# A change to a kernel

A Trainium2 kernel in Tile for eight cores. Each change is traced through the code before it is run; then its result is given, and at the end why.

## The inputs

From the reference program:

~~~python
D_MODEL = 1024
BATCH = 1
SEQ = 512
DEPTH = 1
GRID_W = 64
CTX_LEN = 256
D_MIX = D_MODEL
D_FOURIER = D_MIX // 2
FOURIER_GROUPS = 4
FOURIER_GD = D_FOURIER // FOURIER_GROUPS
D_RG = D_MIX - D_FOURIER
RG_HEADS = 8
RG_HD = D_RG // RG_HEADS
D_IN = D_FOURIER + 2 * D_RG
CONV_W = 4
CONV_PAD_LO = 2
CONV_PAD_HI = CONV_W - 1 - CONV_PAD_LO
RG_C = 8.0
N_EXPERTS = 32
TOP_K = 4
D_FF = D_MODEL
SWIGLU_LIMIT = 7.0
SWIGLU_ALPHA = 1.702
MOE_BLOCK = 256
N_MOD = 6
EPS = 1e-6
kernel_name = 'hybrid_fourier_rglru_moe_dit'
_drawn_inputs = setup_float32
def setup_float32(seed: int = 0) -> dict:
    key = jax.random.key(0)
    ks = jax.random.split(key, 32)
    def nrm(k, shape, scale):
        return jax.random.normal(k, shape, jnp.float32) * scale
    u = jax.random.uniform(ks[14], (DEPTH, 2, D_RG), jnp.float32, 0.9, 0.999)
    a0 = u ** (1.0 / RG_C)
    rg_lam = jnp.log(a0) - jnp.log1p(-a0)
    return {
        'x': nrm(ks[0], (BATCH, SEQ, D_MODEL), 1.0),
        'c': nrm(ks[1], (BATCH, D_MODEL), 1.0),
        'ctx': nrm(ks[2], (BATCH, CTX_LEN, D_MODEL), 1.0),
        'c_ctx': nrm(ks[3], (D_MODEL,), 1.0),
        'w_mod': nrm(ks[4], (DEPTH, D_MODEL, N_MOD * D_MODEL), 0.5 * D_MODEL ** -0.5),
        'b_mod': nrm(ks[5], (DEPTH, N_MOD * D_MODEL), 0.02),
        'g_norm_mix': 1.0 + nrm(ks[6], (DEPTH, D_MODEL), 0.02),
        'g_norm_ffn': 1.0 + nrm(ks[7], (DEPTH, D_MODEL), 0.02),
        'w_in': nrm(ks[8], (DEPTH, D_MODEL, D_IN), D_MODEL ** -0.5),
        'w_fourier': nrm(ks[9], (DEPTH, FOURIER_GROUPS, FOURIER_GD, FOURIER_GD), FOURIER_GD ** -0.5),
        'conv_w': nrm(ks[10], (DEPTH, CONV_W, D_RG), CONV_W ** -0.5),
        'conv_b': nrm(ks[11], (DEPTH, D_RG), 0.02),
        'rg_w_a': nrm(ks[12], (DEPTH, 2, RG_HEADS, RG_HD, RG_HD), RG_HD ** -0.5),
        'rg_b_a': nrm(ks[13], (DEPTH, 2, D_RG), 0.02),
        'rg_w_x': nrm(ks[15], (DEPTH, 2, RG_HEADS, RG_HD, RG_HD), RG_HD ** -0.5),
        'rg_b_x': nrm(ks[16], (DEPTH, 2, D_RG), 0.02),
        'rg_lam': rg_lam,
        'g_out_fourier': 1.0 + nrm(ks[17], (DEPTH, D_FOURIER), 0.02),
        'g_out_rg': 1.0 + nrm(ks[18], (DEPTH, D_RG), 0.02),
        'w_out': nrm(ks[19], (DEPTH, D_MIX, D_MODEL), D_MIX ** -0.5),
        'w_router': nrm(ks[20], (DEPTH, D_MODEL, N_EXPERTS), D_MODEL ** -0.5),
        'b_router': nrm(ks[21], (DEPTH, N_EXPERTS), 0.01),
        'w_gate_up': nrm(ks[22], (DEPTH, N_EXPERTS, D_MODEL, 2 * D_FF), D_MODEL ** -0.5),
        'b_gate_up': nrm(ks[23], (DEPTH, N_EXPERTS, 2 * D_FF), 0.01),
        'w_down': nrm(ks[24], (DEPTH, N_EXPERTS, D_FF, D_MODEL), D_FF ** -0.5),
        'b_down': nrm(ks[25], (DEPTH, N_EXPERTS, D_MODEL), 0.01),
        'g_final': 1.0 + nrm(ks[26], (D_MODEL,), 0.02),
    }
def setup_float32(seed=0):
    import zlib
    import numpy as np
    out = dict(_drawn_inputs(seed))
    spreads = {}
    factors = {'g_norm_mix': 5.076,
     'g_norm_ffn': 3.339,
     'rg_b_a': 8.0,
     'rg_b_x': 8.0,
     'g_out_fourier': 6.766,
     'g_out_rg': 7.54,
     'b_router': 21.202,
     'b_gate_up': 22.649,
     'b_down': 64.0,
     'g_final': 7.827}
    for name, (base, spread) in spreads.items():
        noise = np.random.default_rng([zlib.crc32(name.encode()), seed]).standard_normal(out[name].shape)
        drawn = base * np.exp(spread * noise) if base else spread * noise
        out[name] = jnp.asarray(drawn.astype(out[name].dtype))
    for name, factor in factors.items():
        out[name] = (out[name] * factor).astype(out[name].dtype)
    return out
def setup_inputs():
    return {k: jnp.asarray(v).astype(jnp.bfloat16) for k, v in setup_float32(0).items()}
~~~

## The kernel

This version passes the check below. Parts that the changes do not touch are left out, as marked.

~~~python
import numpy as np
import ml_dtypes
import concourse.bass as bass
import concourse.tile as tile
from concourse import mybir
from concourse.dve_ops import TENSOR_MUL_SAT as MULSAT
F32 = mybir.dt.float32
BF = mybir.dt.bfloat16
ACT = mybir.ActivationFunctionType
OP = mybir.AluOpType
AX = mybir.AxisListType
GROUPS = [list(range(8))]
ALL = ("core_a", "core_b", "hbm")
JW = 3 * 512 + 128
EPS = 1e-6
def input_shard_spec():
    return {
        "w_gate_up": (None, ALL, None, None),
        "b_gate_up": (None, ALL, None),
        "w_down": (None, ALL, None, None),
        "conv_w": (None, None, ALL),
        "conv_b": (None, ALL),
# ... lines 23 to 29 left out
def _constants():
# ... lines 31 to 33 left out
    ones = np.ones((128, 128))
    ang = 2 * np.pi * ((p[:, None] * p[None, :]) % 128) / 128
    iota1 = np.tile(np.arange(1, 129)[None, :], (128, 1))
# ... lines 37 to 45 left out
def kernel(tc, ins, outs):
# ... lines 47 to 52 left out
    vpid = nc.vector.partition_id()
    ts = bass.ts
    ds = bass.ds
    import contextlib
    with contextlib.ExitStack() as es:
# ... lines 58 to 61 left out
        ps2 = es.enter_context(tc.psum_pool(name="ps2", bufs=2))
        nosync = mybir.DependencyInfo(mybir.DependencyClass.NoSync, mybir.DependencyReason.DATA)
        def order(second, first):
            tc.add_manual_dep(second.ins, first.ins.name, nosync, reason="activation tables")
        queue = []
        def fetch(out, in_):
            d = nc.sync.dma_start(out=out, in_=in_)
            if queue:
                order(d, queue[-1])
            queue.append(d)
        mix = contextlib.ExitStack()
        mp = mix.enter_context(tc.sbuf_pool(name="mix", bufs=1))
        cg = mp.tile([26, 128], BF, name="cg")
        cs = cpool.tile([128, 768], BF, name="cs")
# ... lines 76 to 78 left out
        wm1 = mp.tile([128, 8, 256], BF, name="wm1", tag="C")
# ... lines 80 to 84 left out
        ident, upper, ones, ccos, csin, iota1 = (cs[:, ts(i, 128)] for i in range(6))
        xt = mp.tile([128, 6, 1024], BF, name="xt", tag="A")
# ... lines 87 to 89 left out
        fetch(out=xt[:, 2:4, :], in_=xl[:, 2:4, :])
        def tables(name, *after):
            t = nc.scalar.preload_act_table_set(name)
            for a in after:
                order(t, a)
            return t
        NLE = "natural_log_exp_and_others"
        def warm(n, rhs, *after):
            pw = ps2.tile([128, 512], F32, name="sm")
            for _ in range(n):
                a = nc.tensor.matmul(pw[:], ones, rhs, start=True, stop=True)
                for b in after:
                    order(a, b)
        eps_t = cpool.tile([128, 1], F32, name="eps_t")
        nc.vector.memset(eps_t[:], EPS)
        def rstd(dst, src):
            a = nc.scalar.activation(dst, src, ACT.Ln, bias=eps_t[0:src.shape[0], :])
            return a, nc.scalar.activation(dst, dst, ACT.Exp, scale=-0.5)
        tables("exp_and_others")
        tiny = cpool.tile([128, 1], F32, name="tiny")
        nc.vector.memset(tiny[:], 1e-30)
        tinf = keep.tile([128, 4, 4, 128], BF, name="tinf")
        nc.gpsimd.memset(tinf[:].rearrange("p a b c -> p (a b c)"), 0.0)
        onesf = cpool.tile([1, 128], F32, name="onesf")
        nc.vector.memset(onesf[:], 1.0)
        wa = mp.tile([128, 128], BF, name="wa")
        wx = mp.tile([128, 128], BF, name="wx")
        nc.gpsimd.memset(wa[:], 0.0)
        nc.gpsimd.memset(wx[:], 0.0)
        pl = mp.tile([128, 516], BF, name="pl")
        pc = mp.tile([128, 260], BF, name="pc")
        nc.gpsimd.memset(pl[:], 0.0)
        nc.gpsimd.memset(pc[:], 0.0)
        uz = mp.tile([128, 128], BF, name="uz")
        nc.gpsimd.memset(uz[:], 0.0)
        iota5 = cpool.tile([128, 512], F32, name="iota5")
        nc.gpsimd.iota(iota5[:], [[1, 512]], base=1, channel_multiplier=0, allow_small_or_imprecise_dtypes=True)
        iotap = cpool.tile([128, 4], F32, name="iotap")
# ... lines 128 to 130 left out
        thr = cpool.tile([1, 4], F32, name="thr")
        nc.gpsimd.iota(thr[:], [[128, 4]], base=0, channel_multiplier=0, allow_small_or_imprecise_dtypes=True)
        identf = cpool.tile([128, 128], F32, name="identf")
        nc.vector.tensor_copy(identf[:], ident)
        warm(6, cs[:, 0:512])
        pt = ps2.tile([128, 26], BF, name="sm")
        nc.tensor.transpose(pt[:], cg[:], ident[0:26, 0:26])
        cgt = mp.tile([128, 26], F32, name="cgt")
        cgo = nc.vector.tensor_copy(cgt[:], pt[:])
        sg = mp.tile([128, 16], F32, name="sg")
        t1 = tables(NLE, nc.scalar.activation(sg[:], cgt[:, 0:16], ACT.Tanh, scale=0.5))
        nc.vector.tensor_scalar(sg[:], sg[:], 0.5, 0.5, OP.mult, OP.add)
        sil = mp.tile([128, 2, 8], BF, name="sil")
        nc.vector.tensor_tensor(sil[:].rearrange("p a k -> p (a k)"), sg[:], cgt[:, 0:16], OP.mult)
        pm = ps2.tile([128, 2, 2], F32, name="sm")
# ... lines 146 to 149 left out
        mod1 = mp.tile([128, 2, 2], F32, name="mod1")
        nc.vector.tensor_tensor(mod1[:], pm[:], cgt[:, 24:26].unsqueeze(2).to_broadcast([128, 2, 2]), OP.add)
        m1 = mp.tile([128, 8, 2, 2], F32, name="m1")
# ... lines 153 to 158 left out
        hold1 = mp.tile([1, 2], BF, name="hold1")
        nc.gpsimd.tensor_copy(hold1[:], mod1[0:1, 0, :])
        win = mp.tile([128, 8, 320], BF, name="win", tag="D")
# ... lines 162 to 166 left out
        prm = mp.tile([8, 2, 64], BF, name="prm")
        fetch(out=prm[0:4, :, :], in_=ins["conv_w"][0].unsqueeze(1).to_broadcast([4, 2, 64]))
        fetch(out=prm[4:5, :, :], in_=ins["conv_b"][0:1, :].unsqueeze(1).to_broadcast([1, 2, 64]))
        for i, nm in enumerate(("rg_b_a", "rg_b_x", "rg_lam")):
            fetch(out=prm[5 + i:6 + i, :, :], in_=ins[nm][0:1, :, :])
        wab = mp.tile([128, 2, 64], BF, name="wab")
        fetch(out=wab[:, 0, :], in_=ins["rg_w_a"][0, :, 0, :, :].rearrange("d i j -> (d i) j"))
        fetch(out=wab[:, 1, :], in_=ins["rg_w_x"][0, :, 0, :, :].rearrange("d i j -> (d i) j"))
        wm2 = mp.tile([128, 8, 512], BF, name="wm2", tag="F")
        fetch(out=wm2[:], in_=wmod[:, :, ds(pid * 512 + 2048, 512)])
        go = mp.tile([20, 128], BF, name="go")
        fetch(out=go[16:20, :],
                          in_=ins["b_mod"][0, ds(pid * 512 + 2048, 512)].rearrange("(k p) -> k p", p=128))
        fetch(out=go[8:16, :], in_=ins["g_norm_ffn"][0, :].rearrange("(k p) -> k p", p=128))
        fetch(out=go[0:4, :], in_=ins["g_out_fourier"][0, :].rearrange("(r c) -> r c", c=128))
        fetch(out=go[4:8, :], in_=ins["g_out_rg"][0, :].rearrange("(r c) -> r c", c=128))
        fetch(out=win[:, :, 256:320], in_=winv[:, :, ds(pid * 64 + 1024, 64)])
        fetch(out=win[:, :, 0:128], in_=winv[:, :, ds((pid // 2) * 128, 128)])
        wf = mp.tile([128, 64], BF, name="wf")
        fetch(out=wf[:], in_=ins["w_fourier"][0, 0, :, :])
        dft = mp.tile([128, 2, 2, 512], BF, name="dft")
        fetch(out=dft[:], in_=dft_d[:, :].rearrange("p (a k n) -> p a k n", a=2, k=2))
        ss = mp.tile([128, 6], F32, name="ss")
        junk = mp.tile([128, 1024], BF, name="junk", tag="junk")
        junk2 = mp.tile([128, 1024], BF, name="junk2", tag="junk2")
        rs = mp.tile([128, 6], F32, name="rs")
        dg = mp.tile([128, 6, 128], BF, name="dg")
        def stats(js, after=(None, None)):
            for j in js:
                if j % 2 == 0:
                    a = nc.scalar.activation(junk[:], xt[:, j, :], ACT.Square, scale=1.0 / 32, accum_out=ss[:, j:j + 1])
                else:
                    a = nc.vector.scalar_tensor_tensor(junk2[:], xt[:, j, :], 1.0 / 1024, xt[:, j, :], OP.mult,
                                                       OP.mult, accum_out=ss[:, j:j + 1])
                if after[j % 2] is not None:
                    order(a, after[j % 2])
                if j % 2 == 1:
                    a, rl = rstd(rs[:, j - 1:j + 1], ss[:, j - 1:j + 1])
                    order(a, t1)
                    for i in (j - 1, j):
                        nc.vector.tensor_scalar(dg[:, i, :], ident, rs[:, i:i + 1], None, OP.mult)
            return rl
        stats(range(4))
        shb = mp.tile([128, 8, 2], BF, name="shb")
        nc.vector.tensor_copy(shb[:], m1[:, 0:4].rearrange("p r c v -> p (r c) v"))
        csc = mp.tile([128, 2, 8], F32, name="csc")
# ... lines 213 to 215 left out
        xh = mp.tile([128, 8, 768], BF, name="xh", tag="B")
        for k in range(8):
            pa = ps.tile([128, 512], F32, name="big")
            for j in range(4):
                nc.tensor.matmul(pa[:, ts(j, 128)], xt[:, j, ts(k, 128)], dg[:, j, :], start=True, stop=True)
            if k % 2 == 0:
                ev = nc.vector.tensor_scalar(xh[:, k, 0:512], pa[:], csc[:, 0, k:k + 1], None, OP.mult)
            else:
                ea = nc.scalar.activation(xh[:, k, 0:512], pa[:], ACT.Copy, scale=csc[:, 0, k:k + 1])
        rl = stats((4, 5), (ea, ev))
        pxr = ps.tile([128, 512], F32, name="big")
        for k in range(8):
            nc.tensor.matmul(pxr[:], win[:, k, 128:256], xh[:, k, 0:512], start=(k == 0), stop=(k == 7))
        pbias = ps2.tile([128, 8], F32, name="sm")
        for k in range(8):
            nc.tensor.matmul(pbias[:, 2:4], win[:, k, 128:256], shb[:, k, :], start=(k == 0), stop=(k == 7))
        biasc = mp.tile([128, 3], F32, name="biasc")
        nc.vector.tensor_copy(biasc[:, 1:3], pbias[:, 2:4])
        def rows8(ap):
            return ap.rearrange("p (i w t) -> p i w t", w=2, t=64)
        src = rows8(pxr[:])
        h0, h1 = slice(0, 64), slice(64, 128)
        d0 = rows8(pl[h0, 2:514])
        nc.scalar.activation(d0[:, :, 0, :], src[h0, :, 0, :], ACT.Identity, bias=biasc[h0, 1:2])
        nc.vector.tensor_scalar(d0[:, :, 1, ::-1], src[h0, :, 1, :], biasc[h0, 1:2], None, OP.add)
        d1 = rows8(pl[h1, 1:513][:, ::-1])
        pla = nc.scalar.activation(d1[:, :, 0, :], src[h1, :, 0, :], ACT.Identity, bias=biasc[h1, 1:2])
        plv = nc.vector.tensor_scalar(d1[:, :, 1, ::-1], src[h1, :, 1, :], biasc[h1, 1:2], None, OP.add)
        for k in range(0, 8, 2):
            pb = ps.tile([128, 2, 256], F32, name="big")
# ... lines 246 to 249 left out
            if k < 6:
                order(nc.vector.tensor_tensor(xh[:, k:k + 2, 512:768], pb[:],
                                              csc[:, 1, k:k + 2].unsqueeze(2).to_broadcast([128, 2, 256]), OP.mult), plv)
            else:
                for i in range(2):
                    ca = nc.scalar.activation(xh[:, k + i, 512:768], pb[:, i, :], ACT.Copy, scale=csc[:, 1, k + i:k + i + 1])
                    order(ca, pla)
        pxc = ps.tile([128, 512], F32, name="big")
        for k in range(8):
            nc.tensor.matmul(pxc[:, 0:256], win[:, k, 128:256], xh[:, k, 512:768], start=(k == 0), stop=(k == 7))
        pp = ps2.tile([128, 8], BF, name="sm")
        nc.tensor.transpose(pp[:], prm[:].rearrange("p a b -> p (a b)"), ident[0:8, 0:8])
        pt8 = mp.tile([128, 8], F32, name="pt8")
# ... lines 263 to 265 left out
        cdg = mp.tile([128, 4, 128], BF, name="cdg")
# ... lines 267 to 272 left out
        hb = mp.tile([128, 2], F32, name="hb")
        nc.vector.tensor_scalar(hb[:], pt8[:, 5:7], 0.5, None, OP.mult)
        lam = pt8[:, 7:8]
        sp = mp.tile([128, 3], F32, name="sp")
        order(nc.scalar.activation(sp[:, 0:1], lam, ACT.Abs), t1)
        nc.scalar.activation(sp[:, 0:1], sp[:, 0:1], ACT.Exp, scale=-1.0)
        t2 = tables("gelu_apprx_tanh_and_others", nc.scalar.activation(sp[:, 1:2], sp[:, 0:1], ACT.Ln, bias=1.0), rl, ca)
        nc.vector.tensor_scalar(sp[:, 2:3], lam, -1.0, 0.0, OP.mult, OP.max)
        spx = mp.tile([128, 3], F32, name="spx")
        nc.vector.tensor_tensor(spx[:, 0:1], sp[:, 1:2], sp[:, 2:3], OP.add)
# ... lines 283 to 285 left out
        wo = [wpool.tile([128, 4, 1024], BF, name="wo", tag="w%d" % (4 + q)) for q in range(2)]
        wov = ins["w_out"][0].rearrange("(k p) n -> p k n", p=128)
        for q in (1, 0):
            fetch(out=wo[q][:], in_=wov[:, ts(q, 4), :])
        xo = mp.tile([64, 1024], BF, name="xo")
        xov = ins["x"][0].rearrange("(m t) d -> m t d", m=4)
        fetch(out=xo[:], in_=xov[:, ds(pid * 16, 16), :])
        wr = mp.tile([128, 8, 32], BF, name="wr")
        fetch(out=wr[:], in_=ins["w_router"][0].rearrange("(k p) e -> p k e", p=128))
        rowf = mp.tile([2, 512], BF, name="rowf")
        fetch(out=rowf[:], in_=ins["g_final"][:].rearrange("(c d) -> c d", c=2))
        rbr = mp.tile([1, 32], BF, name="rbr")
        fetch(out=rbr[:], in_=ins["b_router"][0:1, :])
        bdn = keep.tile([32, 1024], BF, name="bdn")
        fetch(out=bdn[:], in_=ins["b_down"][0, :, :])
        bgu = mp.tile([64, 128], BF, name="bgu")
        fetch(out=bgu[:], in_=ins["b_gate_up"][0].rearrange("e (c f) -> (e c) f", f=128))
        wgu_t, wd_t = [[None] * 4 for _ in range(4)], [[None] * 2 for _ in range(4)]
        def load(lo, hi, hold=None, copy=nc.scalar.copy):
            for j in range(lo, hi):
                e, c = divmod(j, 6)
                tag = "w%d" % (j % 12)
                pool = wpool if j % 12 < 10 else mo
                t = pool.tile([128, 8, 2, 256], BF, name="w", tag=tag)
                if hold is not None:
                    copy(t[0:1, 0, :, 0:1], hold.unsqueeze(1).to_broadcast([1, 2, 1]))
                if c < 4:
                    src = ins["w_gate_up"][0, e].rearrange("(k p) (h n) -> p k h n", p=128, h=2)
                    for h in range(2):
                        fetch(out=t[:, :, h, :], in_=src[:, :, h, ts(c, 256)])
                    wgu_t[e][c] = t
                else:
                    src = ins["w_down"][0, e].rearrange("(k p) n -> p k n", p=128)
                    if e < 3:
                        fetch(out=t[:].rearrange("p k h n -> p k (h n)"), in_=src[:, :, ts(c - 4, 512)])
                    else:
                        for h in range(2):
                            fetch(out=t[:, :, h, :], in_=src[:, :, ds(512 * h + 256 * (c - 4), 256)])
                    wd_t[e][c - 4] = t
        load(0, 3)
        nc.vector.tensor_scalar(pc[h0, 2:258], pxc[h0, 0:256], biasc[h0, 2:3], None, OP.add)
        nc.scalar.activation(pc[h1, 1:257][:, ::-1], pxc[h1, 0:256], ACT.Identity, bias=biasc[h1, 2:3])
        pcv = ps.tile([128, 512], F32, name="big")
        for k in range(4):
            nc.tensor.matmul(pcv[:], cdg[:, k, :], pl[:, k:k + 512], start=(k == 0), stop=(k == 3))
        pcc = ps.tile([128, 512], F32, name="big")
        for k in range(4):
            nc.tensor.matmul(pcc[:, 0:256], cdg[:, k, :], pc[:, k:k + 256], start=(k == 0), stop=(k == 3))
        xc = mp.tile([128, 768], BF, name="xc")
        xcv = nc.vector.tensor_scalar(xc[:, 0:512], pcv[:], pt8[:, 4:5], None, OP.add)
        nc.scalar.activation(xc[:, 512:768], pcc[:, 0:256], ACT.Identity, bias=pt8[:, 4:5])
        recA = mp.tile([128, 4, 768], F32, name="recA", tag="A")
        th, ti, w_, s1_ = (recA[:, i, :] for i in range(4))
        last_tanh = []
        for wt, dst, col in ((wa, th, 0), (wx, ti, 1)):
            for off, n in ((0, 512), (512, 256)):
                pz = ps.tile([128, 512], F32, name="big")
                lastmm = nc.tensor.matmul(pz[:, 0:n], wt[:], xc[:, off:off + n], start=True, stop=True)
                a = nc.scalar.activation(dst[:, off:off + n], pz[:, 0:n], ACT.Tanh, bias=hb[:, col:col + 1], scale=0.5)
                order(a, t2)
                last_tanh.append(a)
        pgb = ps2.tile([1, 64], F32, name="sm")
        for k in range(8):
            order(nc.tensor.matmul(pgb[:], shb[:, k, 0:1], win[:, k, 256:320], start=(k == 0), stop=(k == 7)), lastmm)
        grb = mp.tile([1, 64], BF, name="grb")
        order(nc.vector.tensor_copy(grb[:], pgb[:]), xcv)
        pg = ps.tile([128, 512], F32, name="big")
        for j in range(4):
            for k in range(8):
                nc.tensor.matmul(pg[:, ts(j, 64)], xh[:, k, ts(j, 128)], win[:, k, 256:320], start=(k == 0), stop=False)
            nc.tensor.matmul(pg[:, ts(j, 64)], ones[0:1, :], grb[:], start=False, stop=True)
        gg = mp.tile([128, 256], F32, name="gg")
        ag = nc.scalar.activation(gg[:], pg[:, 0:256], ACT.Gelu_apprx_tanh)
        order(ag, t2)
        pab = ps2.tile([128, 128], F32, name="sm")
        order(nc.tensor.matmul(pab[:, 0:64], ccos, wf[:], start=True, stop=True), lastmm)
        order(nc.tensor.matmul(pab[:, 64:128], csin, wf[:], start=True, stop=True), lastmm)
        ab = mp.tile([128, 128], BF, name="ab")
        order(nc.vector.tensor_scalar(ab[:], pab[:], 1.0 / 256, None, OP.mult), xcv)
        pgo = ps2.tile([128, 20], BF, name="sm")
        order(nc.tensor.transpose(pgo[:], go[:], ident[0:20, 0:20]), lastmm)
        got = mp.tile([128, 20], F32, name="got")
        order(nc.vector.tensor_copy(got[:], pgo[:]), xcv)
        pm2 = ps2.tile([128, 4], F32, name="sm")
# ... lines 370 to 373 left out
        mod2 = mp.tile([128, 4], F32, name="mod2")
        nc.vector.tensor_tensor(mod2[:], pm2[:], got[:, 16:20], OP.add)
        m2 = mp.tile([128, 8, 4], F32, name="m2")
# ... lines 377 to 381 left out
        pbf = ps2.tile([128, 1], F32, name="sm")
# ... lines 383 to 385 left out
        pu = ps.tile([128, 512], F32, name="big")
        for k in range(8):
            nc.tensor.matmul(pu[:], win[:, k, 0:128], xh[:, k, 0:512], start=(k == 0), stop=(k == 7))
        dgf = mp.tile([128, 4, 128], BF, name="dgf")
        dgf2 = mp.tile([128, 4, 128], BF, name="dgf2")
        recB = mp.tile([128, 2304], F32, name="recB", tag="B")
        dr, sw, hc = (recB[:, a:b] for a, b in ((0, 768), (768, 1536), (1536, 1792)))
        av = mp.tile([128, 768], F32, name="av")[:]
# ... lines 394 to 398 left out
        ut = mp.tile([128, 512], BF, name="ut", tag="ut")
        nc.vector.tensor_scalar(ut[:], pu[:], biasc[:, 0:1], None, OP.add)
        ue = mp.tile([128, 2, 256], BF, name="ue")
# ... lines 402 to 409 left out
        hl = mp.tile([128, 512], BF, name="hl")
        nc.vector.tensor_tensor_scan(hc, av[:, 512:768], dr[:, 512:768], 0.0, OP.mult, OP.add)
        f3 = nc.vector.tensor_tensor_scan(hl[:], av[:, 0:512], dr[:, 0:512], hc[:, 255:256], OP.mult, OP.add)
        idh = mp.tile([128, 64], BF, name="idh")
        nc.gpsimd.tensor_scalar(idh[0:64, :], ident[0:64, 0:64], 0.5, None, OP.mult)
        fi = nc.gpsimd.tensor_scalar(idh[64:128, :], ident[64:128, 64:128], 0.5, None, OP.mult)
        self_ = mp.tile([2, 2, 64], BF, name="self")
        nc.gpsimd.tensor_copy(self_[:], ident[0:2, 0:2].unsqueeze(2).to_broadcast([2, 2, 64]))
        pairm = keep.tile([128, 2, 64], F32, name="pairm")
# ... lines 419 to 421 left out
        scT_ = mp.tile([128, 8], F32, name="scT")
# ... lines 423 to 425 left out
        shh = mp.tile([128, 2, 8], BF, name="shh")
        nc.gpsimd.tensor_copy(shh[:, 0, :], shT)
        nc.gpsimd.tensor_tensor(shh[:, 1, :], shT, shh[:, 0, :], OP.subtract)
        pP = ps.tile([128, 4, 128], F32, name="big")
# ... lines 430 to 435 left out
        P = mp.tile([128, 4, 64], BF, name="P")
        nc.scalar.copy(P[:], pP[:, :, 0:64])
        pF = ps.tile([128, 4, 64], F32, name="big")
        for j in range(4):
# ... lines 440 to 443 left out
        Z = mp.tile([128, 4, 128], BF, name="Z")
        nc.scalar.copy(Z[:, :, 0:64], pF[:])
        pR = [ps.tile([128, 4, 64], F32, name="big") for _ in range(2)]
        hr = mp.tile([128, 256], BF, name="hr")
        hs_ = rows8(hl[:])
        hrv = hr[:].rearrange("p (i t) -> p i t", t=64)
        nc.vector.tensor_copy(hrv[h0, :, ::-1], hs_[h0, :, 1, :])
        nc.scalar.copy(hrv[h1, :, ::-1], hs_[h1, ::-1, 1, :])
        for j in range(4):
            for w in range(2):
# ... lines 454 to 459 left out
        zs = mp.tile([128, 4, 64], F32, name="zs")
# ... lines 461 to 463 left out
        cat = mp.tile([64, 8, 128], BF, name="cat")
# ... lines 465 to 469 left out
        pcr = ps2.tile([1, 32], F32, name="sm")
# ... lines 471 to 474 left out
        crow = mp.tile([1, 32], F32, name="crow")
        nc.scalar.copy(crow[:], pcr[:])
        pcb = ps2.tile([64, 32], F32, name="sm")
        nc.tensor.matmul(pcb[:], onesf[:, 0:64], crow[:], start=True, stop=True)
        rcst = mp.tile([64, 32], F32, name="rcst")
# ... lines 480 to 482 left out
        pbg = ps2.tile([128, 64], BF, name="sm")
        nc.tensor.transpose(pbg[:], bgu[:], ident[0:64, 0:64])
        bgut = keep.tile([128, 4, 16], F32, name="bgut")
        nc.vector.tensor_copy(bgut[:], pbg[:].rearrange("p (e c) -> p e c", e=4))
        bsg = keep.tile([128, 4, 8], F32, name="bsg")
        nc.vector.tensor_scalar(bsg[:], bgut[:, :, 0:8], 1.702, None, OP.mult)
        bup = keep.tile([128, 4, 8], F32, name="bup")
        nc.vector.tensor_scalar(bup[:], bgut[:, :, 8:16], 7.0, None, OP.add)
        pxo = ps.tile([128, 8, 64], F32, name="big")
        for k in range(8):
            nc.tensor.matmul(pxo[:, k, :], xo[:, ts(k, 128)], ident[0:64, 0:64], start=True, stop=True)
        x1T = keep.tile([128, 8, 64], F32, name="x1T")
        order(nc.scalar.copy(x1T[:], pxo[:]), zc)
        px1 = [ps.tile([128, 4, 64], F32, name="big") for _ in range(2)]
        warm(7, cs[:, 0:512], lastR)
        sq = mp.tile([64, 2], F32, name="sq")
        jk = mp.tile([64, 8, 64], BF, name="jk", tag="junk")
        jk2 = mp.tile([64, 8, 64], BF, name="jk2", tag="junk2")
# ... lines 501 to 505 left out
        cat2 = mp.tile([64, 2, 8, 64], BF, name="cat2")
        pct = ps.tile([128, 8, 64], BF, name="big")
        ct = mp.tile([128, 8, 64], BF, name="ct")
# ... lines 509 to 521 left out
        ha = keep.tile([128, 4, 1088], BF, name="ha")
        hg = keep.tile([64, 1088], BF, name="hg")
        sqx = mp.tile([128, 8, 64], BF, name="sqx")
        xs = mp.tile([128, 8, 64], F32, name="xs")
        xsh = mp.tile([128, 8, 64], BF, name="xsh")
        for b in range(2):
# ... lines 528 to 533 left out
            if b == 0:
                nc.scalar.copy(xsh[:, ks, :], xs[:, ks, :])
            else:
                nc.vector.tensor_copy(xsh[:, ks, :], xs[:, ks, :])
        pst = ps.tile([128, 2, 64], F32, name="big")
        for k in range(8):
            nc.tensor.matmul(pst[:, 0, :], ones, sqx[:, k, :], start=(k == 0), stop=(k == 7))
        for k in range(8):
            nc.tensor.matmul(pst[0:64, 1, 0:1], sqx[:, k, :], ones[:, 0:1], start=(k == 0), stop=(k == 7))
        sb = mp.tile([128, 64], F32, name="sb")
        sc_ = mp.tile([64, 1], F32, name="sc_")
# ... lines 545 to 548 left out
        plg = ps2.tile([64, 32], F32, name="sm")
        for k in range(8):
            nc.tensor.matmul(plg[:], xsh[:, k, :], wr[:, k, :], start=(k == 0), stop=(k == 7))
        lg = mp.tile([64, 32], F32, name="lg")
        nc.vector.scalar_tensor_tensor(lg[:], plg[:], sc_[:], rcst[:], OP.mult, OP.add)
        hT = mp.tile([128, 8, 64], BF, name="hT")
        phg = ps.tile([64, 8, 128], BF, name="big")
        hcp = []
        for eng, ks in ((nc.vector, slice(0, 3)), (nc.gpsimd, slice(3, 8))):
# ... lines 558 to 560 left out
            for k in range(ks.start, ks.stop):
                lt = nc.tensor.transpose(phg[:, k, :], hT[:, k, :], ident)
            a = nc.scalar.copy(hg[:, ks.start * 128:ks.stop * 128], phg[:, ks, :])
            hcp.append(a)
        top = mp.tile([64, 8], F32, name="top")
        nc.vector.max(top[:], lg[:])
        msk = mp.tile([64, 32], F32, name="msk")
        nmx = mp.tile([64, 1], F32, name="nmx")
        nc.vector.tensor_scalar(nmx[:], top[:, 0:1], -1.0, None, OP.mult)
        ex = mp.tile([64, 32], F32, name="ex")
        t4 = tables("sigmoid_and_others", nc.scalar.activation(ex[:], lg[:], ACT.Exp, bias=nmx[:]), *hcp)
        nc.vector.tensor_scalar(msk[:], lg[:], top[:, 3:4], None, OP.is_ge)
        gsum = mp.tile([64, 1], F32, name="gsum")
# ... lines 574 to 577 left out
        nc.vector.tensor_tensor(hg[:, 1056:1088], lg[:], hg[:, 1024:1056], OP.subtract)
        with tc.collective(replica_groups=GROUPS, shared_outs=[ha[:]], sems=1) as cc:
            (recv,) = cc.sems
            inc = cc.remote_dma_broadcast_einops(
                ha[:], hg[:], remote_sem=recv, repeat="R (m q) d -> S (R q) m d", sizes={"q": 16})
            cc.wait_inc(recv, inc, acquire=[ha[:]])
        hold3 = keep.tile([1, 2], BF, name="hold3")
        nc.gpsimd.tensor_copy(hold3[:], hg[0:1, 1022:1024])
        load(4, 5, hold3[0:1, 0:1], nc.gpsimd.tensor_copy)
        gtf = keep.tile([128, 512], F32, name="gtf")
        gfin = keep.tile([128, 512], BF, name="gfin")
        pb_ = ps.tile([128, 512], F32, name="big")
        for c, d_ in enumerate((dgf, dgf2)):
            for k in range(4):
                nc.gpsimd.tensor_scalar(d_[:, k, :], ident, m2t[:, 24 + 4 * c + k:25 + 4 * c + k], None, OP.mult)
            order(nc.tensor.matmul(pb_[ts(c, 64), :], ones[:, 0:64], d_[:].rearrange("p a b -> p (a b)"),
                                   start=True, stop=True), lt)
        order(nc.scalar.copy(gtf[:], pb_[:]), hcp[-1])
        pb_ = ps.tile([128, 512], F32, name="big")
        order(nc.tensor.matmul(pb_[:], self_[:].rearrange("p c t -> p (c t)"), rowf[:], start=True, stop=True), lt)
        order(nc.scalar.copy(gfin[:], pb_[:]), hcp[-1])
        x1c = keep.tile([128, 512], F32, name="x1c")
        gbt = keep.tile([32, 64], BF, name="gbt")
        warm(9, cs[:, 0:512], lt)
        mix.close()
        ffn = contextlib.ExitStack()
        mo = ffn.enter_context(tc.sbuf_pool(name="moe", bufs=1))
        mo2 = ffn.enter_context(tc.sbuf_pool(name="moe2", bufs=2))
        mo3 = ffn.enter_context(tc.sbuf_pool(name="moe3", bufs=3))
        info = mo.tile([128, 512 + JW], BF, name="info")
        nc.gpsimd.memset(info[:, 512:1024], 0.0)
        info3 = mo.tile([128, 512], BF, name="info3")
        nc.gpsimd.memset(info3[:], 0.0)
        act3 = mo.tile([128, 8, 512], BF, name="act3")
        ci = mo.tile([1, 16], mybir.dt.int32, name="ci")
        nc.gpsimd.memset(ci[:], 0)
        oT = mo.tile([128, 512 + 8 * JW], BF, name="oT", tag="oT")
        (nc.gpsimd.memset(oT[:, 512:].rearrange("p (k j) -> p k j", k=8)[:, :, 0:512], 0.0))
        nc.gpsimd.memset(act3[:].rearrange("p a b -> p (a b)"), 0.0)
        load(5, 6)
        load(9, 24)
        gm = mo.tile([128, 4, 4], F32, name="gm")
        nc.vector.tensor_tensor(gm[:], ha[:, :, ds(vpid * 4 + 1024, 4)], ha[:, :, ds(vpid * 4 + 1056, 4)], OP.add)
        mk = mo.tile([128, 4, 4], BF, name="mk")
        nc.vector.tensor_scalar(mk[:], gm[:], 0.0, None, OP.is_gt)
        pcnt = ps2.tile([1, 4], F32, name="sm")
        for m in range(4):
            nc.tensor.matmul(pcnt[:], ones[:, 0:1], mk[:, m, :], start=(m == 0), stop=(m == 3))
        ppos = ps2.tile([128, 4, 4], F32, name="sm")
        nc.tensor.matmul(ppos[:], upper, mk[:], start=True, stop=False)
        for m in range(3):
            lp = nc.tensor.matmul(ppos[:, m + 1:4, :], ones, mk[:, m:m + 1, :].to_broadcast([128, 3 - m, 4]),
                             start=False, stop=(m == 2))
        warm(6, ha[:, 0, 0:512], lp)
        cnt = mo.tile([1, 4], F32, name="cnt")
        nc.vector.tensor_copy(cnt[:], pcnt[:])
        nc.vector.tensor_scalar(ci[:, 0:4], cnt[:], 1.0, None, OP.max)
        nc.vector.tensor_tensor_scan(ci[:, 4:7][:, ::-1], onesf[:, 0:3], cnt[:, 0:3][:, ::-1], 0.0, OP.mult, OP.add)
        tot = mo.tile([1, 1], F32, name="tot")
        nc.vector.tensor_copy(tot[:], ci[:, 4:5])
        cols = mo.tile([1, 8], F32, name="cols")
        nc.vector.tensor_scalar(cols[:, 0:4], thr[:], tot[:], 511.0, OP.is_lt, OP.mult)
        nc.vector.tensor_scalar(cols[:, 4:8], thr[:], cnt[:, 3:4], 511.0, OP.is_lt, OP.mult)
        nc.vector.tensor_scalar(ci[:, 8:16], cols[:], 1.0, None, OP.add)
        pmk = mo.tile([128, 4, 4], F32, name="pmk")
        xop = nc.vector.scalar_tensor_tensor(pmk[:], ppos[:], 1.0, mk[:], OP.add, OP.mult)
        nc.vector.tensor_copy(tinf[:, :, :, 2], ha[:, :, ds(vpid * 4 + 1024, 4)])
        nc.vector.tensor_copy(tinf[:, :, :, 3], ha[:, :, ds(vpid * 4 + 1056, 4)])
        ET = mybir.EngineType
        regs = {}
        for eng, et in ((nc.tensor, ET.PE), (nc.vector, ET.DVE), (nc.scalar, ET.Activation)):
            _, vals = nc.values_load_multi_w_load_instructions(
                ci[0:1, 0:16], engines=[et], min_val=0, max_val=2048,
                skip_runtime_bounds_check_because="counts of selected tokens: N in 1..512, offsets in 0..2048")
            for e in range(4):
                eng.move_shape([eng.shape_register(e)], [[(1, vals[e])]])
            regs[et] = vals
        for i in range(1, 4):
            nc.tensor.move_shape([nc.tensor.shape_register(3 + i)], [[(1, regs[ET.PE][8 + i])]])
            nc.tensor.move_shape([nc.tensor.shape_register(6 + i)], [[(1, regs[ET.PE][12 + i])]])
            nc.scalar.move_shape([nc.scalar.shape_register(18 + i)], [[(1, regs[ET.Activation][12 + i])]])
        def shp(eng, e, ap):
            return ap.shape_from_register(eng.shape_register(e))
        last_sig = []
        big_ = 3.0e38
        s7 = float(7.0 / (1.0 + np.exp(-1.702 * 7.0)))
        def slot_info(off, st, info=info):
            pin = ps2.tile([128, 4], BF, name="sm")
            nc.tensor.transpose(pin[:], info[0:4, ds(off + (512 if info is not info3 else 0), 128)], ident[0:4, 0:4])
            sl = mo2.tile([128, 2], F32, name="sl")
            iv = mo2.tile([128, 4], F32, name="iv")
            nc.vector.tensor_copy(iv[:], pin[:])
            nc.vector.scalar_tensor_tensor(sl[:, 0:1], iv[:, 1:2], 128.0, iv[:, 0:1], OP.mult, OP.add)
            nc.vector.tensor_tensor(sl[:, 1:2], iv[:, 2:3], iv[:, 3:4], OP.add)
            nc.vector.tensor_scalar(sl[:, 0:1], sl[:, 0:1], -127.0, None, OP.add)
            nc.vector.tensor_scalar(st, iota5[:], sl[:, 0:1], sl[:, 1:2], OP.is_equal, OP.mult)
        def slot_rows(off, o, hh, n):
            po = ps.tile([128, 4, 128], BF, name="big")
            for i, k in enumerate((2 * hh, 2 * hh + 1, 4 + 2 * hh, 5 + 2 * hh)):
                nc.tensor.transpose(po[:, i, :], oT[:, ds(off + (512 + k * JW), 128)], ident)
            if n % 2 == 0:
                nc.scalar.copy(o, po[:])
            else:
                nc.vector.tensor_copy(o, po[:])
        def overflow(yov):
            total = nc.values_load(ci[0:1, 4:5], min_val=0, max_val=1536,
                                   skip_runtime_bounds_check_because="three experts have at most 3 * 512 tokens")
            with tc.If(total > 512):
                zero = mo3.tile([128, 128], BF, name="zero", tag="sgm")
                nc.vector.memset(zero[:], 0.0)
                def zeros(n):
                    return zero[:].unsqueeze(1).to_broadcast([128, n // 128, 128])
                vt = regs[ET.Activation][4]
                nc.scalar.move_shape([nc.scalar.shape_register(16)], [[(1, 128), (0, 2)]])
                for k in range(8):
# ... lines 693 to 699 left out
                sto = mo3.tile([128, 512], BF, name="sto", tag="gt")
                oso = mo.tile([128, 1024], BF, name="oso", tag="act")
                with tc.For_i(4, (total + 127) // 128, 1) as i:
# ... lines 703 to 705 left out
                    for m in range(4):
                        for hh in range(2):
                            py = ps.tile([128, 512], F32, name="big")
                            nc.tensor.matmul(py[:], sto[:, ts(m, 128)], oso[:, ts(hh, 512)], start=True, stop=True)
                            nc.vector.tensor_tensor(yov[:, m, ts(hh, 512)], yov[:, m, ts(hh, 512)], py[:], OP.add)
        IW, OW = (512 + JW) // 512, (512 + 8 * JW) // 512
        xes = [None] * 4
        acts = [None] * 4
        def gather(e):
            S = mo.tile([128, 4, 512], BF, name="S", tag="S")
            for m in range(4):
                if e == 0:
                    nc.vector.tensor_scalar(shp(nc.vector, e, S[:, m, :]), shp(nc.vector, e, iota5[:]),
                                            pmk[:, m, e:e + 1], None, OP.is_equal)
                else:
                    nc.gpsimd.tensor_scalar(S[:, m, :], iota5[:], pmk[:, m, e:e + 1], None, OP.is_equal)
            xe = mo.tile([128, 8, 512], BF, name="xe", tag="xe")
            xes[e] = xe
            for k in range(8):
                px = ps.tile([128, 512], F32, name="big")
                for m in range(4):
                    nc.tensor.matmul(shp(nc.tensor, e, px[:]), ha[:, m, ts(k, 128)], shp(nc.tensor, e, S[:, m, :]),
                                     start=(m == 0), stop=(m == 3))
                if k % 2 == 0:
                    nc.scalar.activation(shp(nc.scalar, e, xe[:, k, :]), shp(nc.scalar, e, px[:]), ACT.Copy)
                else:
                    nc.vector.tensor_copy(shp(nc.vector, e, xe[:, k, :]), shp(nc.vector, e, px[:]))
            if e < 3:
                nc.scalar.move_shape([nc.scalar.shape_register(17)], [[(1, nvs[e]), (voffs[e] + 512, 2)]])
                nc.scalar.move_shape([nc.scalar.shape_register(18)], [[(1, nvs[e]), (0, 2)]])
            pinf = ps.tile([128, 512], F32, name="big")
            for m in range(4):
                nc.tensor.matmul(shp(nc.tensor, e, pinf[:]), tinf[:, m, e, :], shp(nc.tensor, e, S[:, m, :]),
                                 start=(m == 0), stop=(m == 3))
            if e == 3:
                nc.scalar.activation(shp(nc.scalar, e, info3[:]), shp(nc.scalar, e, pinf[:]), ACT.Copy)
                return
            nc.scalar.activation(shp(nc.scalar, 17, info[:, 0:IW * 512]),
                                 shp(nc.scalar, 18, pinf[:].unsqueeze(1).to_broadcast([128, IW, 512])), ACT.Copy)
        def gate_up(e):
            act = act3 if e == 3 else mo.tile([128, 8, 512], BF, name="act", tag="act")
            acts[e] = act
            xe = xes[e]
            for mm in range(8):
                pgu = []
                for half in range(2):
                    pz = ps.tile([128, 512], F32, name="big")
# ... lines 753 to 756 left out
                sgm = mo3.tile([128, 512], BF, name="sgm")
                a = nc.scalar.activation(shp(nc.scalar, e, sgm[:]), shp(nc.scalar, e, pgu[0][:]), ACT.Sigmoid,
                                         bias=bsg[:, e, mm:mm + 1], scale=1.702)
                if e == 0:
                    order(a, t4)
                last_sig[:] = [a]
                gt = mo3.tile([128, 512], BF, name="gt")
                rl_ = mo3.tile([128, 512], F32, name="rl_")
                if mm % 2 == 0:
                    nc.scalar.activation(shp(nc.scalar, e, gt[:]), shp(nc.scalar, e, pgu[0][:]), ACT.Identity,
                                         bias=bgut[:, e, mm:mm + 1])
                    nc.vector.tensor_scalar(shp(nc.vector, e, rl_[:]), shp(nc.vector, e, pgu[1][:]),
                                            bup[:, e, mm:mm + 1], 0.0, OP.add, OP.max)
                else:
                    nc.vector.tensor_scalar(shp(nc.vector, e, gt[:]), shp(nc.vector, e, pgu[0][:]),
                                            bgut[:, e, mm:mm + 1], None, OP.add)
                    nc.scalar.activation(shp(nc.scalar, e, rl_[:]), shp(nc.scalar, e, pgu[1][:]), ACT.Relu,
                                         bias=bup[:, e, mm:mm + 1])
                u1 = mo3.tile([128, 512], BF, name="u1")
                nc.vector.tensor_scalar(shp(nc.vector, e, u1[:]), shp(nc.vector, e, rl_[:]),
# ... lines 777 to 779 left out
                t_ = mo3.tile([128, 512], BF, name="t_")
# ... lines 781 to 783 left out
            product(e, 7, *prev)
        def product(e, mm, t_, u1):
            nc.vector.custom_op(MULSAT, out=shp(nc.vector, e, acts[e][:, mm, :]), in0=shp(nc.vector, e, t_[:]),
                                in1=shp(nc.vector, e, u1[:]), s0=big_, s1=-big_)
        def down(e, ks):
            nc.scalar.move_shape([nc.scalar.shape_register(16)], [[(1, nvs[e]), (0, 2)]])
            for k in ks:
                nc.scalar.move_shape([nc.scalar.shape_register(8 + k)], [[(1, nvs[e]), (voffs[e] + (512 + k * JW), 2)]])
                pd = ps.tile([128, 512], F32, name="big")
                for f in range(8):
                    nc.tensor.matmul(shp(nc.tensor, e, pd[:]), wd_t[e][k // 4][:, f, (k % 4) // 2, ts(k % 2, 128)],
                                     shp(nc.tensor, e, acts[e][:, f, :]), start=(f == 0), stop=(f == 7))
                nc.scalar.activation(shp(nc.scalar, 8 + k, oT[:, 0:OW * 512]),
                                     shp(nc.scalar, 16, pd[:].unsqueeze(1).to_broadcast([128, OW, 512])), ACT.Copy)
        nvs = regs[ET.Activation][0:4]
        voffs = list(regs[ET.Activation][5:7]) + [0]
        def own_tokens():
            px = ps.tile([128, 4, 128], F32, name="big")
            for k in range(8):
                nc.tensor.transpose(px[ts(k // 4, 64), k % 4, :], x1T[:, k, :], identf[:])
            pgt = ps2.tile([32, 64], BF, name="sm")
            nc.tensor.transpose(pgt[:], hg[:, 1024:1056], ident[0:64, 0:64])
            nc.vector.tensor_copy(gbt[:], pgt[:])
            pbd = ps.tile([128, 512], F32, name="big")
            for c in range(2):
                nc.tensor.matmul(pbd[ts(c, 64), :], gbt[:], bdn[:, ts(c, 512)], start=True, stop=True)
            nc.vector.tensor_tensor(x1c[:], pbd[:], gtf[:], OP.mult)
            nc.vector.tensor_tensor(x1c[:], x1c[:], px[:].rearrange("p a b -> p (a b)"), OP.add)
# ... lines 812 to 818 left out
        yov = wpool.tile([128, 4, 1024], BF, name="yov", tag="w0")
        sts = mo.tile([128, 4, 512], BF, name="sts", tag="S")
        osl = mo.tile([128, 2, 4, 512], BF, name="osl", tag="act")
        for i in range(4):
            slot_info(128 * i, sts[:, i, :])
        for hh in range(2):
            for i in range(4):
                slot_rows(128 * i, osl[:, hh, i, :], hh, i)
            for m in range(4):
                py = ps.tile([128, 512], F32, name="big")
# ... lines 829 to 833 left out
                if m % 2 == 0:
                    nc.vector.tensor_copy(yov[:, m, ts(hh, 512)], py[:])
                else:
                    nc.scalar.copy(yov[:, m, ts(hh, 512)], py[:])
        overflow(yov)
        sts = mo.tile([128, 4, 512], BF, name="sts", tag="S")
# ... lines 840 to 842 left out
        yrs = [wpool.tile([128, 8, 256], BF, name="yr", tag="w%d" % (1 + hh)) for hh in range(2)]
        osl = mo.tile([128, 2, 4, 512], BF, name="osl", tag="xe")
        yaccs = mo.tile([128, 2, 2, 4, 256], BF, name="yaccs", tag="act")
        t5 = tables(NLE, *last_sig)
        def some(eng, r, i, ap):
            return shp(eng, r + i, ap) if i > 0 else ap
        for hh in range(2):
            wd = wd_t[3][hh][:].rearrange("p k h n -> p k (h n)")
            for i in range(4):
                pd = ps.tile([128, 512], F32, name="big")
# ... lines 853 to 857 left out
            for m in range(4):
                py = ps.tile([128, 512], F32, name="big")
# ... lines 860 to 870 left out
        x2 = wpool.tile([128, 512], F32, name="x2", tag="w3")
        xg = wpool.tile([128, 512], F32, name="xg", tag="w4")
        s2 = mo.tile([128, 4], F32, name="s2")
        jk4 = mo3.tile([128, 256], BF, name="jk4", tag="sgm")
        pn = ps2.tile([128, 1], F32, name="sm")
        for hh in range(2):
            hs = ts(hh, 256)
            pf = ps.tile([128, 256], F32, name="big")
# ... lines 879 to 887 left out
        fos = [mo3.tile([128, 256], BF, name="fo", tag=t) for t in ("gt", "u1")]
        fas = [wpool.tile([128, 2, 4, 256], BF, name="fa", tag="w%d" % (5 + hh)) for hh in range(2)]
# ... lines 890 to 902 left out
~~~

## The check

Each version is built for the chip and then run in the instruction-level simulator with its race detector on. The run must end, and the outputs must be finite and agree with the reference within bounds. A version can fail by a data race, a semaphore race, a deadlock, NaN or inf, wrong values, a read of memory that it has not written, or a refusal by the build. The simulator fills memory that was never written with NaN and refuses most reads of bytes that still belong to an earlier tile. Tile gives a tile its slot at its first write; tiles of one tag take their slots in the order in which the code first writes them, while other ready work may be reordered; a deadlock over slots is found when the kernel is built. The race detector takes semaphore waits and drains, with what follows from them, as order. Queue order serves between TensorE's matmuls and transposes, except in the row-tile case below; on another engine it does not order a compute instruction's write after an earlier compute instruction's read, whatever the distance. It also counts as data races, when nothing orders them, two engines on one PSUM bank and 32-partition quadrant, reads included; two matmuls from different row tiles of one tiling mode into one bank and quadrant; and two Pool instructions in which different Q7 cores both read or both write the same 16 partitions, the cores being counted from each operand's start partition. A wait on an engine's compute instruction covers its earlier compute instructions. Most reads of SBUF or PSUM bytes last written under another tensor's name are refused, padding included.

## Change 1, to the kernel above

~~~diff
--- before.py
+++ after.py
@@ -301,7 +301,11 @@
         bgu = mp.tile([64, 128], BF, name="bgu")
         fetch(out=bgu[:], in_=ins["b_gate_up"][0].rearrange("e (c f) -> (e c) f", f=128))
         wgu_t, wd_t = [[None] * 4 for _ in range(4)], [[None] * 2 for _ in range(4)]
-        def load(lo, hi, hold=None, copy=nc.scalar.copy):
+        def expert(w, e, where):
+            if where is None:
+                return w[0, e]
+            return w[0, ds(where[e - 2], 1)].rearrange("o d n -> (o d) n")
+        def load(lo, hi, hold=None, copy=nc.scalar.copy, where=None):
             for j in range(lo, hi):
                 e, c = divmod(j, 6)
                 tag = "w%d" % (j % 12)
@@ -310,12 +314,12 @@
                 if hold is not None:
                     copy(t[0:1, 0, :, 0:1], hold.unsqueeze(1).to_broadcast([1, 2, 1]))
                 if c < 4:
-                    src = ins["w_gate_up"][0, e].rearrange("(k p) (h n) -> p k h n", p=128, h=2)
+                    src = expert(ins["w_gate_up"], e, where).rearrange("(k p) (h n) -> p k h n", p=128, h=2)
                     for h in range(2):
                         fetch(out=t[:, :, h, :], in_=src[:, :, h, ts(c, 256)])
                     wgu_t[e][c] = t
                 else:
-                    src = ins["w_down"][0, e].rearrange("(k p) n -> p k n", p=128)
+                    src = expert(ins["w_down"], e, where).rearrange("(k p) n -> p k n", p=128)
                     if e < 3:
                         fetch(out=t[:].rearrange("p k h n -> p k (h n)"), in_=src[:, :, ts(c - 4, 512)])
                     else:
@@ -615,22 +619,26 @@
         (nc.gpsimd.memset(oT[:, 512:].rearrange("p (k j) -> p k j", k=8)[:, :, 0:512], 0.0))
         nc.gpsimd.memset(act3[:].rearrange("p a b -> p (a b)"), 0.0)
         load(5, 6)
-        load(9, 24)
+        load(9, 12)
         gm = mo.tile([128, 4, 4], F32, name="gm")
         nc.vector.tensor_tensor(gm[:], ha[:, :, ds(vpid * 4 + 1024, 4)], ha[:, :, ds(vpid * 4 + 1056, 4)], OP.add)
         mk = mo.tile([128, 4, 4], BF, name="mk")
         nc.vector.tensor_scalar(mk[:], gm[:], 0.0, None, OP.is_gt)
-        pcnt = ps2.tile([1, 4], F32, name="sm")
+        pcnt = ps2.tile([128, 4], F32, name="sm")
         for m in range(4):
-            nc.tensor.matmul(pcnt[:], ones[:, 0:1], mk[:, m, :], start=(m == 0), stop=(m == 3))
+            nc.tensor.matmul(pcnt[:], ones, mk[:, m, :], start=(m == 0), stop=(m == 3))
         ppos = ps2.tile([128, 4, 4], F32, name="sm")
         nc.tensor.matmul(ppos[:], upper, mk[:], start=True, stop=False)
         for m in range(3):
             lp = nc.tensor.matmul(ppos[:, m + 1:4, :], ones, mk[:, m:m + 1, :].to_broadcast([128, 3 - m, 4]),
                              start=False, stop=(m == 2))
         warm(6, ha[:, 0, 0:512], lp)
+        cb = mo.tile([128, 4], F32, name="cb")
+        nc.vector.tensor_copy(cb[:], pcnt[:])
         cnt = mo.tile([1, 4], F32, name="cnt")
-        nc.vector.tensor_copy(cnt[:], pcnt[:])
+        nc.vector.tensor_copy(cnt[:], cb[0:1, :])
+        nc.vector.tensor_tensor(cnt[:, 2:3], cb[0:1, 2:3], cb[0:1, 3:4], OP.max)
+        nc.vector.tensor_tensor(cnt[:, 3:4], cb[0:1, 2:3], cb[0:1, 3:4], OP.min)
         nc.vector.tensor_scalar(ci[:, 0:4], cnt[:], 1.0, None, OP.max)
         nc.vector.tensor_tensor_scan(ci[:, 4:7][:, ::-1], onesf[:, 0:3], cnt[:, 0:3][:, ::-1], 0.0, OP.mult, OP.add)
         tot = mo.tile([1, 1], F32, name="tot")
@@ -639,11 +647,39 @@
         nc.vector.tensor_scalar(cols[:, 0:4], thr[:], tot[:], 511.0, OP.is_lt, OP.mult)
         nc.vector.tensor_scalar(cols[:, 4:8], thr[:], cnt[:, 3:4], 511.0, OP.is_lt, OP.mult)
         nc.vector.tensor_scalar(ci[:, 8:16], cols[:], 1.0, None, OP.add)
-        pmk = mo.tile([128, 4, 4], F32, name="pmk")
-        xop = nc.vector.scalar_tensor_tensor(pmk[:], ppos[:], 1.0, mk[:], OP.add, OP.mult)
-        nc.vector.tensor_copy(tinf[:, :, :, 2], ha[:, :, ds(vpid * 4 + 1024, 4)])
-        nc.vector.tensor_copy(tinf[:, :, :, 3], ha[:, :, ds(vpid * 4 + 1056, 4)])
+        pmk = mo.tile([128, 3, 4, 4], F32, name="pmk")
+        nc.vector.scalar_tensor_tensor(pmk[:, 0], ppos[:], 1.0, mk[:], OP.add, OP.mult)
+        nc.vector.tensor_copy(pmk[:, 1], ha[:, :, ds(vpid * 4 + 1024, 4)])
+        nc.vector.tensor_copy(pmk[:, 2], ha[:, :, ds(vpid * 4 + 1056, 4)])
+        flag = mo.tile([128, 2], F32, name="flag")
+        nc.gpsimd.tensor_tensor(flag[:, 0:1], cb[:, 3:4], cb[:, 2:3], OP.is_gt)
+        nc.gpsimd.tensor_scalar(flag[:, 1:2], flag[:, 0:1], -1.0, 1.0, OP.mult, OP.add)
+        which = mo.tile([1, 2], mybir.dt.int32, name="which")
+        nc.gpsimd.tensor_scalar(which[:, 0:1], flag[0:1, 0:1], 2.0, None, OP.add)
+        nc.gpsimd.tensor_scalar(which[:, 1:2], flag[0:1, 1:2], 2.0, None, OP.add)
+        def exchanged(dst, src, shape, name):
+            for i in range(2):
+                a, b = (mo.tile(shape, F32, name=name + str(2 * i + j)) for j in range(2))
+                nc.gpsimd.tensor_scalar(a[:], src[i], flag[:, 1:2], None, OP.mult)
+                nc.gpsimd.tensor_scalar(b[:], src[1 - i], flag[:, 0:1], None, OP.mult)
+                nc.gpsimd.tensor_tensor(dst[i], a[:], b[:], OP.add)
+        pms = mo.tile([128, 2, 3, 4], F32, name="pms")
+        exchanged([pms[:, i] for i in range(2)], [pmk[:, :, :, 2 + i] for i in range(2)], [128, 3, 4], "xp")
+        for v in range(2):
+            nc.gpsimd.tensor_copy(tinf[:, :, 0:2, 2 + v], pmk[:, 1 + v, :, 0:2])
+            nc.gpsimd.tensor_copy(tinf[:, :, 2:4, 2 + v], pms[:, :, 1 + v, :].rearrange("p e m -> p m e"))
+        bgs = mo.tile([128, 2, 16], F32, name="bgs")
+        exchanged([bgs[:, i] for i in range(2)], [bgut[:, 2 + i] for i in range(2)], [128, 16], "xb")
+        nc.gpsimd.tensor_copy(bgut[:, 2:4], bgs[:])
+        nc.gpsimd.tensor_scalar(bsg[:, 2:4], bgs[:, :, 0:8], 1.702, None, OP.mult)
+        nc.gpsimd.tensor_scalar(bup[:, 2:4], bgs[:, :, 8:16], 7.0, None, OP.add)
+        def position(e, m):
+            return pmk[:, 0, m, e:e + 1] if e < 2 else pms[:, e - 2, 0, m:m + 1]
         ET = mybir.EngineType
+        _, wv = nc.values_load_multi_w_load_instructions(
+            which[0:1, 0:2], engines=[ET.SP], min_val=2, max_val=3,
+            skip_runtime_bounds_check_because="2 + (0 or 1)")
+        load(12, 24, where=wv)
         regs = {}
         for eng, et in ((nc.tensor, ET.PE), (nc.vector, ET.DVE), (nc.scalar, ET.Activation)):
             _, vals = nc.values_load_multi_w_load_instructions(
@@ -716,9 +752,9 @@
             for m in range(4):
                 if e == 0:
                     nc.vector.tensor_scalar(shp(nc.vector, e, S[:, m, :]), shp(nc.vector, e, iota5[:]),
-                                            pmk[:, m, e:e + 1], None, OP.is_equal)
+                                            position(e, m), None, OP.is_equal)
                 else:
-                    nc.gpsimd.tensor_scalar(S[:, m, :], iota5[:], pmk[:, m, e:e + 1], None, OP.is_equal)
+                    nc.gpsimd.tensor_scalar(S[:, m, :], iota5[:], position(e, m), None, OP.is_equal)
             xe = mo.tile([128, 8, 512], BF, name="xe", tag="xe")
             xes[e] = xe
             for k in range(8):
~~~

### Trace

1. Hunks in order.
 - `load` gains `where`, and `expert(w, e, where)` picks a static or a register-indexed expert.
 - `load(9, 24)` becomes `load(9, 12)`, with `load(12, 24, where=wv)` later; pool tags w0 to w11 are unchanged.
 - `pcnt` grows from [1,4] to [128,4] in ps2 (tag "sm"). `cb` [128,4] is new. `cnt[2]` and `cnt[3]` become the max and min.
 - `pmk` becomes [128,3,4,4] (position, gate high, gate low). New tiles: `flag`, `which`, `pms`, `bgs`, `xp0..3`, `xb0..3`. Columns 2 and 3 of `tinf` and experts 2 and 3 of `bgut`, `bsg` and `bup` are rewritten by Pool.
 - An SP register load of `which` is added. `gather` takes its scalars from `position(e, m)`.

2. `pcnt`: `nc.tensor.matmul(pcnt[:], ones, mk[:, m, :], ...)`. `ones` is [128,128] and `mk[:, m, :]` is [128,4], so the output is 128 x 4 fp32, 16 bytes of one bank. start is at m=0 and stop at m=3. Every partition holds the same four counts. Does the third "sm" tile, `pw` of `warm(6, ...)`, wait on something behind it? It needs `pcnt` released, whose only reader is the `cb` copy on Vector. That copy waits for the four matmuls, not for the warm ones. No cycle.

3. Counts. With n2=40, n3=70: `cnt` is copied as (n0,n1,40,70), then `OP.max` and `OP.min` on `cb[0:1, ...]` give (n0,n1,70,40). The sources are `cb`, not `cnt`, so the overwrite of column 2 does not spoil column 3. The reversed scan gives ci[6]=70, ci[5]=n1+70, ci[4]=n0+n1+70. `voffs` = (ci[5], ci[6], 0) still packs slots 0, 1 and 2. The total stays at most 1536, the bound in `overflow`. `thr` against `cnt[:, 3:4]` now sees 40, slot 3's count.

4. Do flag and index agree with that order? `flag[:, 0:1]` is n3 > n2, here 1; `flag[:, 1:2]` = 1*(-1)+1 = 0. `which` = (2+1, 2+0) = (3, 2). Slot 2 fetches expert 3 with 70 tokens, slot 3 fetches expert 2 with 40. For n2 >= n3 the flag is 0 and `which` = (2, 3); a tie leaves the order alone and max equals min. Count and selection agree in all cases.

5. `exchanged`, first call. i=0: a = src[0]*flag1, b = src[1]*flag0, dst[0] = a+b. i=1: the sources swap roles. With flag0=1, dst[0]=src[1] and dst[1]=src[0]. The names are xp0, xp1 for i=0 and xp2, xp3 for i=1, so no tag is shared; xb likewise. Shapes: `pmk[:, :, :, 2 + i]` is [128,3,4], as are a, b and `pms[:, i]`. Second call: `bgut[:, 2 + i]` is [128,16], into `bgs[:, i]`. Factors are exactly 0 or 1 and sources are written and finite, so no rounding or NaN appears. Gate halves come from bf16 `ha`, pass through fp32, and return to bf16 `tinf` exactly.

6. `tinf` layout is (m, e, column), as `tinf[:, m, e, :]` in `gather` uses it. `pmk[:, 1 + v, :, 0:2]` is (m,e) [128,4,2]. `pms[:, :, 1 + v, :]` is (e,m) [128,2,4], rearranged to (m,e). Both halves match. Column 2 gets v=0, high; column 3 gets v=1, low, as before.

7. Positions. `position(1, m)` is `pmk[:, 0, m, 1:2]`; `position(3, m)` is `pms[:, 1, 0, m:m + 1]`, expert 2's position when swapped. Each is a [128,1] fp32 scalar. Positions are counted within each expert's own mask column, so moving the column is enough.

8. Biases. `bgs` is computed from the old `bgut[:, 2:4]`, then copied back; `bsg` and `bup` are rebuilt with 1.702 and 7.0, the earlier constants. Could `gate_up(2)` see old values? `bgut`, `bsg` and `bup` are tiles, and the write precedes those reads in code, so the dependency tracking puts waits there. `b_down` enters through `gbt` and `bdn` by global expert number and needs no exchange.

9. Pool legality. The Trainium skill's PSUM page bars GpSimd from PSUM. Inputs here are `cb`, `pmk`, `flag`, `bgut`, `bgs`, `pms` and the tiles a and b of `exchanged`, all SBUF; `ppos` is read only by Vector. Each operand starts at partition 0, so core k stays on partitions 16k to 16k+15, and `flag[0:1, ...]` is core 0's own. No cross-core conflict. A Pool `tensor_tensor` with `OP.is_gt` is new; the Trainium skill lists no restriction on that comparison, though it does not show it either. This remains a small build risk.

10. Dynamic weight access. `w[0, ds(where[e - 2], 1)]` is [1,1024,n]; "(o d) n" merges a size-1 dimension whose stride equals d*n, then "(k p)" splits 1024 into 8 x 128. j=12: e=2, c=0, where[0], tag w0. j=17: e=2, c=5, `w_down`. j=18: e=3, where[1]. j=23: e=3, c=5, tag w11. Values 2 to 3 plus one stay within four local experts. The `e < 3` layout choice goes by slot, and so does its consumer `wd_t[3]`. The register is loaded for ET.SP, the engine `fetch` issues on.

11. Deadlock question: `which` needs `ha`, then PE, Vector and Pool work. Do any of those need fetches 12 to 23? No; they use `ha`, `upper`, `ones` and `bgut`. Fetches 9 to 11 precede the load in code and wait only for work before it, such as the close of `mix`. Slot w0 is freed by `gate_up(0)`, which needs loads 0 to 3 and `gather(0)`, neither behind fetch 12 on SP. `yov` takes w0 after j=12 in code, unchanged.

12. Space, in bytes per partition. wpool 10*8192 = 81920. moe: info 4352, info3 1024, act3 8192, oT 27648, S 4096, xe 8192, act 8192, w10 and w11 16384, together 78080. moe3: 12288 + 6144 = 18432. keep about 25376, cpool about 4736, small tiles about 480. Sum about 209024 against about 208 KiB. Growth in 32-byte units: cb, flag, which 96; pmk 128; pms 96; xp 256; bgs 128; xb 256; 960 in all. About 3000 remain, less any tile in left-out lines. It fits as far as printed.

13. `xop` is no longer assigned. No printed line reads it; left-out lines cannot be checked. `which` is int32, written in both columns by Pool before the SP load, so no unwritten read.

14. Weighing: counts, indices, gates, positions, biases and weights are exchanged by one flag consistently. The riskiest new access is the register-indexed fetch; `which` = 2 + flag and 2 + (1 - flag), with the SP load before `load(12, 24, where=wv)`, closes it. Residual risk is build acceptance and unseen lines. The forecast is a pass.

Verdict before the run: it passes the check (chance of passing: 80 in 100).

### Result

The version was refused by the build.

~~~text
AssertionError: tensor_tensor on nc.gpsimd: is_gt with in0 dt.float32, in1 dt.float32 and out dt.float32 has no Pool-engine datapath: with a floating-point out the Pool engine runs only pow, or add, subtract and mult on floating-point inputs (neuron-cc: NCC_IBIR766 "the Pool engine only supports pow/add/subtract/mult for float TensorTensor", or NCC_IXCG966 / NCC_IXCG083 when in0 is a 32- or 64-bit integer); use nc.vector.tensor_tensor
~~~

## Trying a fix

Step 9 named this build risk: `is_gt` in the float32 Pool `tensor_tensor` that writes `flag[:, 0:1]`. Vector must run that comparison; no other printed Pool `tensor_tensor` compares. Step 13's dropped name `xop` is likely read in a left-out line, so its assignment returns.

~~~diff
--- before.py
+++ after.py
@@ -649,9 +649,9 @@
         nc.vector.tensor_scalar(ci[:, 8:16], cols[:], 1.0, None, OP.add)
         pmk = mo.tile([128, 3, 4, 4], F32, name="pmk")
-        nc.vector.scalar_tensor_tensor(pmk[:, 0], ppos[:], 1.0, mk[:], OP.add, OP.mult)
+        xop = nc.vector.scalar_tensor_tensor(pmk[:, 0], ppos[:], 1.0, mk[:], OP.add, OP.mult)
         nc.vector.tensor_copy(pmk[:, 1], ha[:, :, ds(vpid * 4 + 1024, 4)])
         nc.vector.tensor_copy(pmk[:, 2], ha[:, :, ds(vpid * 4 + 1056, 4)])
         flag = mo.tile([128, 2], F32, name="flag")
-        nc.gpsimd.tensor_tensor(flag[:, 0:1], cb[:, 3:4], cb[:, 2:3], OP.is_gt)
+        nc.vector.tensor_tensor(flag[:, 0:1], cb[:, 3:4], cb[:, 2:3], OP.is_gt)
         nc.gpsimd.tensor_scalar(flag[:, 1:2], flag[:, 0:1], -1.0, 1.0, OP.mult, OP.add)
         which = mo.tile([1, 2], mybir.dt.int32, name="which")
~~~

The comparison moves to Vector with the same SBUF operands and 0 or 1 output, and Tile makes the Pool readers wait for it. No space is added, and `xop` again names the position instruction. The remaining Pool `tensor_tensor` calls only add floats. The build stopped early, so the Pool writes to int32 `which`, the register-indexed fetches and the estimate of about 3000 spare bytes remain untested. A pass is somewhat likelier than not. Chance of passing: 66 in 100.

The patched version was refused by the build.

~~~text
(Matmult: I-1773)Source Kernel "test_kernel:timed_kernel"File "kernel.py",line 839 [INTERNAL_ERROR] [NCC_IBIR151] PSUM partition on transpose matrix multiplication outputs must be 0, got partition 64 instead! - Please open a support ticket at https:/issues/new. You may also be able to obtain more information using the 'XLA_IR_DEBUG' and 'XLA_HLO_DEBUG' environment variables.
~~~

### A second try, on top of the first

The first fault is gone: the message names no Pool comparison. Another refusal now shows. Counting through the hunk that moves line 716 to 752, line 839 is the transpose in `own_tokens`. Its output is `px[ts(k // 4, 64), k % 4, :]`: k = 0 to 3 start at PSUM partition 0, k = 4 to 7 at 64, the partition refused. Change 1 does not edit this line, and the message does not say why the unchanged kernel got past it. A repair must put the same float32 values on partitions 64 to 127 without transpose mode. A plain matmul does: `x1T[:, k, :]` as stationary operand against `identf` gives its transpose, [64,128]. `pb_` and `pbd` already take plain matmuls at `ts(c, 64)`. Every other printed transpose writes from partition 0.

~~~diff
--- before.py
+++ after.py
@@ -837,5 +837,5 @@
             px = ps.tile([128, 4, 128], F32, name="big")
             for k in range(8):
-                nc.tensor.transpose(px[ts(k // 4, 64), k % 4, :], x1T[:, k, :], identf[:])
+                nc.tensor.matmul(px[ts(k // 4, 64), k % 4, :], x1T[:, k, :], identf[:], start=True, stop=True)
             pgt = ps2.tile([32, 64], BF, name="sm")
             nc.tensor.transpose(pgt[:], hg[:, 1024:1056], ident[0:64, 0:64])
~~~

No transpose is left at partition 64 in a printed line. Operands, shapes and space stay as they were; each float32 result is one value times 1 plus zeros, and each matmul closes its own group, so later starts in the bank clear no open sum. Risks are a left-out transpose at another partition, and faults of the register-indexed fetches, int32 `which` or slot order that the refusal may still hide. A pass is more likely than not. Chance of passing: 66 in 100.

The patched version passed the check.

The patch cures the fault for the check and keeps the whole exchange; the patched version was not run on a chip. "Vector must run" is too strong: the message refuses only this form on Pool. "only add floats" is false: `shh` subtracts. `xop` was a guess at left-out lines. Nor do the runs show that transpose mode must go: the kernel above passes with that line.

## Why change 1 failed

The rule that decides the case comes from the build's message: with a floating-point output, a Pool `tensor_tensor` has only pow and, on floating-point inputs, add, subtract and mult. The printed kernel kept to it: `shh` subtracts, and `S` compares on Pool through `tensor_scalar`.

The second refusal gives another limit, for the transpose in `own_tokens`: by the message, its PSUM output must start at partition 0. The kernel above breaks it in `own_tokens` and passes, so the runs do not show that change 1 brought that refusal about, nor why it appeared.

On a chip. The build refuses this version, so no program exists and nothing reaches a chip.

The trace in hindsight. Step 9 went wrong. It reached the exact instruction, "A Pool `tensor_tensor` with `OP.is_gt` is new", and closed it as "a small build risk". That the trace had found no restriction was taken as permission.

The printed code gave a sign, not proof: no printed Pool `tensor_tensor` compares. The change brought in an untried combination of engine, instruction form, operator and dtype, in the only added Pool `tensor_tensor` whose operator is not arithmetic. The exact rule had to be known beforehand.

Step 12's total of about 209024 bytes, before the growth of 960, agrees with the printed tiles if `wpool`, `keep` and `cpool`, whose declarations are left out, hold one buffer per tag. The patched version declares the same tiles and builds, so space was not the fault. Step 14 ranked the register-indexed fetch as the riskiest access; the patched version keeps that fetch and passes.

Nothing in the trace bears on the transpose in `own_tokens`, which the change leaves alone. Step 13's caution about `xop` stays open.

To carry over. When a change puts a `tensor_tensor` on Pool, check the operator together with the operand dtypes: by the build's message, with a floating-point output only pow, or add, subtract and mult on floating-point inputs, are accepted, so a float `is_gt` between two tensors with a floating-point output is refused there. Moving it to Vector, as the message advises, is one way out.
